# A change to a kernel

A Trainium2 kernel in Tile for eight cores. Each change is traced through the code before it is run; then its result is given, and at the end why.

## The inputs

From the reference program:

~~~python
D_MODEL = 1024
BATCH = 1
SEQ = 256
DEPTH = 2
N_EVEN = (DEPTH + 1) // 2
N_ODD = DEPTH // 2
D_FF = 2816
N_MOD = 9
EPS = 1e-6
ATT_HEADS = 4
ATT_QK_DIM = 64
ATT_V_DIM = 2 * ATT_QK_DIM
QK_COLS = ATT_HEADS * 2 * ATT_QK_DIM
ATT_WIDTH = ATT_HEADS * ATT_V_DIM
Q_BLOCK = 128
POOL_WINDOWS = (2, 4, 8, 16)
POOL_GROUPS = len(POOL_WINDOWS)
POOL_WIDTH = D_MODEL // 2
POOL_GROUP_DIM = POOL_WIDTH // POOL_GROUPS
AB_IN_WIDTH = 2 * QK_COLS + ATT_WIDTH + POOL_WIDTH
MIX_WIDTH = ATT_WIDTH + POOL_WIDTH
CONV_WIDTH = D_MODEL
CONV_K = 3
kernel_name = "hybrid_diffattn_pool_shortconv_macaron_adaln"
_drawn_inputs = setup_float32
def setup_float32(seed: int = 0) -> dict:
    key = jax.random.key(0)
    ks = jax.random.split(key, 24)
    f32 = jnp.float32
    def nrm(k, shape, scale):
        return jax.random.normal(k, shape, f32) * scale
    D = D_MODEL
    return {
        "x": nrm(ks[0], (BATCH, SEQ, D), 1.0),
        "c": nrm(ks[1], (BATCH, D), 1.0),
        "norm_g": 1.0 + nrm(ks[2], (DEPTH, 3, D), 0.05),
        "w_ada": nrm(ks[3], (DEPTH, D, N_MOD * D), D ** -0.5),
        "b_ada": nrm(ks[4], (DEPTH, N_MOD * D), 0.02),
        "ffn_wg": nrm(ks[5], (DEPTH, 2, D, D_FF), D ** -0.5),
        "ffn_wu": nrm(ks[6], (DEPTH, 2, D, D_FF), D ** -0.5),
        "ffn_wd": nrm(ks[7], (DEPTH, 2, D_FF, D), D_FF ** -0.5),
        "w_in_ab": nrm(ks[8], (N_EVEN, D, AB_IN_WIDTH), D ** -0.5),
        "qk_norm_g": 1.0 + nrm(ks[9], (N_EVEN, 2, ATT_QK_DIM), 0.05),
        "lambda_q1": nrm(ks[10], (N_EVEN, ATT_QK_DIM), 0.1),
        "lambda_k1": nrm(ks[11], (N_EVEN, ATT_QK_DIM), 0.1),
        "lambda_q2": nrm(ks[12], (N_EVEN, ATT_QK_DIM), 0.1),
        "lambda_k2": nrm(ks[13], (N_EVEN, ATT_QK_DIM), 0.1),
        "subln_g": 1.0 + nrm(ks[14], (N_EVEN, ATT_V_DIM), 0.05),
        "pool_w": nrm(ks[15], (N_EVEN, POOL_GROUPS, POOL_GROUP_DIM, POOL_GROUP_DIM), POOL_GROUP_DIM ** -0.5),
        "pool_scale": 1.0 + nrm(ks[16], (N_EVEN, POOL_WIDTH), 0.1),
        "w_out_ab": nrm(ks[17], (N_EVEN, MIX_WIDTH, D), MIX_WIDTH ** -0.5),
        "w_in_c": nrm(ks[18], (N_ODD, D, 3 * CONV_WIDTH), D ** -0.5),
        "conv_w": nrm(ks[19], (N_ODD, CONV_K, CONV_WIDTH), CONV_K ** -0.5),
        "w_out_c": nrm(ks[20], (N_ODD, CONV_WIDTH, D), CONV_WIDTH ** -0.5),
    }
def setup_float32(seed=0):
    import zlib
    import numpy as np
    out = dict(_drawn_inputs(seed))
    spreads = {}
    factors = {'qk_norm_g': 4.14, 'lambda_q1': 8.0, 'lambda_q2': 3.016, 'subln_g': 2.844}
    for name, (base, spread) in spreads.items():
        noise = np.random.default_rng([zlib.crc32(name.encode()), seed]).standard_normal(out[name].shape)
        drawn = base * np.exp(spread * noise) if base else spread * noise
        out[name] = __import__('jax').numpy.asarray(drawn.astype(out[name].dtype))
    for name, factor in factors.items():
        out[name] = (out[name] * factor).astype(out[name].dtype)
    return out
def setup_inputs():
    return {k: jnp.asarray(v).astype(jnp.bfloat16) for k, v in setup_float32(0).items()}
~~~

## The kernel

This version passes the check below. Parts that the changes do not touch are left out, as marked.

~~~python
import math
import numpy as np
import ml_dtypes
import concourse.bass as bass
from concourse import mybir
BF = mybir.dt.bfloat16
F32 = mybir.dt.float32
ALU = mybir.AluOpType
AF = mybir.ActivationFunctionType
AX = mybir.AxisListType
GROUPS = [list(range(8))]
ALL = ("core_a", "core_b", "hbm")
EPS = 1e-6
LAM_INIT = 0.8 - 0.6 * math.exp(-0.3 * 0)
NEG = -1e30
ENG = mybir.EngineType
C_MASK, C_MSA, C_MSB, C_MPB, C_BLK, C_STK, C_END = 0, 256, 320, 384, 448, 576, 640
def _const_tables():
    tab = np.zeros((8, 128, C_END), np.float32)
    p = np.arange(128)[:, None]
    for pid in range(8):
        h, j = pid // 2, pid % 2
# ... lines 23 to 48 left out
def kernel(tc, ins, outs):
# ... lines 50 to 54 left out
    with tc.sbuf_pool(name="wt", bufs=1) as W, tc.sbuf_pool(name="sb", bufs=2) as S, \
# ... lines 56 to 58 left out
        V, A, T, G = nc.vector, nc.scalar, nc.tensor, nc.gpsimd
# ... lines 60 to 62 left out
        bada = W.tile([18, 1024], BF, name="bada")
        pr1 = W.tile([32, 128], BF, name="pr1")
# ... lines 65 to 70 left out
        wa = [W.tile([128, 9216], BF, name=f"wa{l}") for l in range(2)]
        wg = {(l, f): W.tile([128, 8, 352], BF, name=f"wg{l}{f}") for l in range(2) for f in range(2)}
        wu = {(l, f): W.tile([128, 8, 352], BF, name=f"wu{l}{f}") for l in range(2) for f in range(2)}
        wd = {(l, f): W.tile([128, 3, 1024], BF, name=f"wd{l}{f}") for l in range(2) for f in range(2)}
        wqk = W.tile([128, 8, 2, 128], BF, name="wqk")
        wvu = W.tile([128, 8, 2, 128], BF, name="wvu")
        wpool = W.tile([128, 128], BF, name="wpool")
        woab = W.tile([128, 8, 128], BF, name="woab")
        wc = W.tile([128, 8, 3, 128], BF, name="wc")
        woc = W.tile([128, 8, 128], BF, name="woc")
        pieces = []
        def piece(us, out, in_, i=0):
            pieces.append((us, out, in_, i))
        def p_up(key, w, src):
            for q in range(4):
                piece(0.54, w[key][:, 2 * q:2 * q + 2, :],
                      ins[src][key[0], key[1], q * 256:q * 256 + 256].rearrange("(t p) n -> p t n", p=128))
        def p_dn(l, f):
            for k in range(3):
                rows = 128 if k < 2 else 96
                piece(0.78, wd[l, f][0:rows, k, :], ins["ffn_wd"][l, f, k * 128:k * 128 + rows])
        def p_ada(l, i0, i1):
            for i in range(i0, i1):
                piece(0.78, wa[l][:, i * 1024:i * 1024 + 1024],
                      ins["w_ada"][l, bass.ds(pid * 128, 128), i * 1024:i * 1024 + 1024], i)
# ... lines 96 to 100 left out
        def p_sq(dst, src):
            for q in range(2):
                piece(0.73, dst[:, 4 * q:4 * q + 4], src[:, 4 * q:4 * q + 4])
# ... lines 104 to 123 left out
        def feed(us, ev=None):
            bank[0] += us
            last[0] = ev
            while pieces and bank[0] > 0.3:
                t, out, in_, _ = pieces.pop(0)
                d = ld(out=out, in_=in_)
                if ev is not None:
                    tc.add_manual_dep(d.ins, ev.ins.name, sync_dep, reason="load pacing")
                bank[0] -= t
        def need(*tiles):
            def waiting():
                return any(p_[1].tensor is t_[:].tensor or p_[1].tensor.name == t_[:].tensor.name
                           for p_ in pieces for t_ in tiles)
            while waiting():
                feed(max(0.0, 0.31 - bank[0]), last[0])
        ad = A.dma_start
        c8 = W.tile([128, 8], BF, name="c8")
        ad(out=c8[:], in_=ins["c"].rearrange("o (p t) -> p (o t)", t=8))
        xr = W.tile([128, 2, 128], BF, name="xr")
        ad(out=xr[:], in_=ins["x"][0].rearrange("(b p) f -> p b f", p=128))
        idt = W.tile([128, 128], BF, name="idt")
        ad(out=idt[:], in_=id_d[:])
        pr2 = W.tile([32, 128], BF, name="pr2")
        V.memset(pr2[:], 0.0)
        w0c = W.tile([128, 8, 2, 128], BF, name="w0c")
# ... lines 149 to 154 left out
        ccol = W.tile([128, 1], BF, name="ccol")
        tab = W.tile([128, C_END], BF, name="tab")
# ... lines 157 to 159 left out
        def start_chain(n, ev=None):
            while len(chain) < n:
                t, out, in_, _ = pieces.pop(0)
                d = ld(out=out, in_=in_)
                if len(chain) >= 5:
                    tc.add_manual_dep(d.ins, chain[-4].ins.name, sync_dep, reason="load pacing")
                elif ev is not None:
                    tc.add_manual_dep(d.ins, ev.ins.name, sync_dep, reason="load pacing")
                chain.append(d)
        start_chain(2)
        def load_pr2():
            gd(out=pr2[0:3, :], in_=ins["conv_w"][0])
            gd(out=pr2[3:4, :], in_=ins["pool_scale"][:, :])
            gd(out=pr2[4:5, :], in_=ins["subln_g"][:, :])
            for s in range(2):
                gd(out=pr2[5:7, s * 64:s * 64 + 64], in_=ins["qk_norm_g"][0])
            for i, n in enumerate(("lambda_q1", "lambda_k1", "lambda_q2", "lambda_k2")):
                gd(out=pr2[7 + i:8 + i, 0:64], in_=ins[n][:, :])
        ident = idt[:]
        blk = tab[:, C_BLK:C_BLK + 128]
        wide = W.tile([128, 512], BF, name="wide")
        V.memset(wide[:], 1.0)
        ones = wide[:, 0:128]
        def warm(dst, n):
            d = dst.rearrange("p a b -> p (a b)") if len(dst.shape) == 3 else dst
            for _ in range(n):
                mm(d, ones, wide[:, 0:d.shape[1]], start=True, stop=True)
        negh = W.tile([128, 1], F32, name="negh")
        V.memset(negh[:], -0.5)
        epst = W.tile([128, 1], F32, name="epst")
        V.memset(epst[:], EPS)
        early = W.tile([128, 64], BF, name="early")
# ... lines 192 to 194 left out
        vbuf = W.tile([128, 258], BF, name="vbuf")
        V.memset(vbuf[:, 0:2], 0.0)
        coef = W.tile([128, 1], F32, name="coef")
        V.memset(coef[:], 1.0)
        class Exchange:
            def __init__(self, stream, dsts):
                self.cm = tc.collective(replica_groups=GROUPS, shared_outs=dsts, sems=len(dsts), stream=stream)
                self.cc, self.i = self.cm.__enter__(), 0
            def send(self, dst, src, kind, pattern):
                r = self.cc.sems[self.i]
                self.i += 1
                inc = self.cc.remote_dma_broadcast_einops(dst, src, remote_sem=r, **{kind: pattern})
                self.cc.wait_inc(r, inc, acquire=[dst])
                if self.i == len(self.cc.sems):
                    self.cm.__exit__(None, None, None)
        ex = [None]
        def allgather(dst, src):
            ex[0].send(dst, src, "repeat", "R p f -> S p R f")
        def alltoall(dst, src):
            ex[0].send(dst, src, "rearrange", "R p S f -> S p R f")
        def split(dst_hl, src):
            V.tensor_copy(dst_hl[0], src)
            V.tensor_tensor(dst_hl[1], src, dst_hl[0], ALU.subtract)
        spin = PU.tile([128, 512], F32, tag="u", name="spin")
        warm(spin[:], 6)
        cf = W.tile([128, 9], F32, name="cf")
        A.activation(cf[:, 0:8], c8[:], AF.Silu)
        chl = W.tile([128, 9, 2], BF, name="chl")
        split((chl[:, 0:8, 0], chl[:, 0:8, 1]), cf[:, 0:8])
        par = W.tile([128, 64], F32, name="par")
        identf = W.tile([128, 128], F32, name="identf")
        pt_ps = PM.tile([128, 32], BF, tag="m")
        x32 = W.tile([128, 2, 128], F32, name="x32")
        xps = [PM.tile([128, 128], BF, tag="m", name="xp") for hb in range(2)]
        for hb in range(2):
# ... lines 230 to 232 left out
        modv = [W.tile([128, 9], F32, name=f"modv{l}") for l in range(2)]
        avec, gvec, shv = {}, {}, {}
        def derive(l, i0, i1, tmp):
            def v0():
                V.tensor_tensor(modv[l][:, i0:i1], tmp, par[:, l * 9 + i0:l * 9 + i1], ALU.add)
            def v1():
                for s in range(3):
                    if i0 <= 3 * s + 2 < i1:
                        g = gvec[l, s] = W.tile([128, 1], F32, name=f"g{l}{s}")
                        V.tensor_scalar(g[:], modv[l][:, 3 * s + 2:3 * s + 3], 1.0 if s == 1 else 0.5, None, ALU.mult)
            def v15():
                for s in range(3):
                    if i0 <= 3 * s < i1:
                        v = shv[l, s] = W.tile([128, 2], BF, name=f"sh{l}{s}")
                        V.tensor_copy(v[:, 0:1], modv[l][:, 3 * s:3 * s + 1])
                for s in range(3):
                    if i0 <= 3 * s + 1 < i1:
                        a = avec[l, s] = W.tile([128, 1], F32, name=f"a{l}{s}")
                        V.scalar_tensor_tensor(a[:], modv[l][:, 3 * s + 1:3 * s + 2], 1.0,
                                               par[:, 18 + l * 3 + s:19 + l * 3 + s], ALU.add, ALU.mult)
                v2()
            def v2():
                for s in range(3):
                    if i0 <= 3 * s < i1:
                        v = shv[l, s]
                        V.tensor_tensor(v[:, 1:2], modv[l][:, 3 * s:3 * s + 1], v[:, 0:1], ALU.subtract)
            return [v0, v1, v15]
        def mods_mm(l, i0, i1):
            n = i1 - i0
            while any(p_[1].tensor.name == wa[l][:].tensor.name and p_[3] < i1 for p_ in pieces):
                feed(max(0.0, 0.31 - bank[0]), last[0])
            ps = PM.tile([128, 8, n, 2], F32, tag="m", name="mods")
            for i in range(n):
                for m in range(8):
                    col = (i0 + i) * 1024 + m * 128
                    mm(ps[:, m, i, :], wa[l][:, col:col + 128], chl[:, 8, :], start=True, stop=True)
            return ps
        def mods_pack(ps, dst, n):
            f = S.tile([128, 8, n], F32, tag=f"msum{n}", bufs=1, name="msum")
            V.tensor_reduce(f[:], ps[:], AX.X, ALU.add)
            V.tensor_copy(dst[:, :, 0:n], f[:])
            V.tensor_tensor(dst[:, :, n:2 * n], f[:], dst[:, :, 0:n], ALU.subtract)
        def mods_get(l, i0, i1, src):
            n = i1 - i0
            tmp = S.tile([128, n], F32, tag=f"mtmp{l}{i0}", bufs=1, name="mtmp")
            def v():
                V.tensor_reduce(tmp[:], src().rearrange("p s (z i) -> p i s z", z=2), AX.XY, ALU.add)
            return [v] + derive(l, i0, i1, tmp[:])
        ST = ("A", "B")
        class Half:
            pass
        nop = lambda: None
        hv = [Half(), Half()]
        for h_ in hv:
            h_.msg, h_.rn, h_.yq = None, [], []
        def open_ex(stream, what):
            dsts = []
            for w in what.split():
                if w[0] == "m":
                    dsts.append(mrcv[:])
                    continue
                h = hv["AB".index(w[1])]
                n = w[1]
                if w[0] == "r":
                    h.rn.append((S.tile([128, 8, 136], BF, tag="rcv" + n, name="rcv" + n), 128 + int(w[2:] or 0)))
                    dsts.append(h.rn[-1][0][:, :, 0:h.rn[-1][1]])
                elif w[0] == "y":
                    h.yq.append(S.tile([128, 8, 131], BF, tag="y" + n, name="y" + n))
                    dsts.append(h.yq[-1][:])
                else:
                    h.fin = S.tile([128, 8, 128], BF, tag="y" + n, name="fin" + n)
                    dsts.append(h.fin[:])
            ex[0] = Exchange(stream, dsts)
        def y_sq(hb):
            h = hv[hb]
            h.sq = S.tile([128, 128], BF, tag="sq", name="sq")
            A.activation(h.sq[:], x32[:, hb, :], AF.Square)
        def y_msg(hb, l, s, eng):
            h = hv[hb]
            if h.msg is None:
                h.msg = S.tile([128, 131], BF, tag=f"ymsg{hb}", name="ymsg")
            eng.tensor_copy(h.msg[:, 128:130], shv[l, s][:])
            return eng.tensor_scalar(h.msg[:, 0:128], x32[:, hb, :], avec[l, s][:], None, ALU.mult)
        def y_sum(hb):
            h = hv[hb]
            if h.msg is None:
                h.msg = S.tile([128, 131], BF, tag=f"ymsg{hb}", name="ymsg")
            sp = PM.tile([128, 1], F32, tag="m", name="sp")
            mm(sp[:], h.sq[:], ones[:, 0:1], start=True, stop=True)
            h.ssev = V.tensor_scalar(h.msg[:, 130:131], sp[:], 1.0 / 1024, EPS / 8, ALU.mult, ALU.add)
        def y_send(hb, us=1.5):
            h = hv[hb]
            h.yn = h.yq.pop(0)
            allgather(h.yn[:], h.msg[:])
            h.msg = None
            feed(us, h.ssev)
        def norm(hb):
            h = hv[hb]
            h.y = h.yn
            ss = S.tile([128, 1], F32, tag="ss")
            V.tensor_reduce(ss[:], h.y[:, :, 130], AX.X, ALU.add)
            h.rc = S.tile([128, 1], F32, tag=f"rc{hb}")
            nc.gpsimd.tensor_tensor(h.rc[:], ss[:], negh[:], ALU.pow)
        def norm_bcast(hb):
            h = hv[hb]
            rp = PM.tile([128, 128], F32, tag="m")
            mm(rp[:], h.rc[:].broadcast_to([128, 128]), identf[:], start=True, stop=True)
            h.rb = S.tile([128, 128], F32, tag=f"rb{hb}")
            A.copy(h.rb[:], rp[:])
        def rb2(hb, rows, n):
            return hv[hb].rb[0:rows].rearrange("p (o f) -> p o f", o=1).broadcast_to([rows, n, 128])
        bias_t = {(l, f): W.tile([128, 3, 2], F32, name=f"bu{l}{f}") for l in range(2) for f in range(2)}
        def up_mm(l, f, hb, mt, gi, alone=False):
            h = hv[hb]
            n = 130 if hb == 0 else 128
            rows = 128 if mt < 2 else 96
            if gi == 0:
                h.ps[mt] = PU.tile([128, 2, 132], F32, tag="u", name="ups")
            elif alone:
                h.ps[mt] = PM.tile([128, 2, 132], F32, tag="m", name="ups")
            w = (wg, wu)[gi][l, f]
            need(w)
            for k in range(8):
                mm(h.ps[mt][0:rows, 0 if alone else gi, 0:n], w[:, k, mt * 128:mt * 128 + rows], h.y[:, k, 0:n],
                   start=k == 0, stop=k == 7)
        def up_t(l, f, hb, mt, gi=None):
            h = hv[hb]
            rows = 128 if mt < 2 else 96
            b = bias_t[l, f]
            if gi != 1:
                h.t[mt] = S.tile([128, 2, 128], BF, tag="t", bufs=3, name="t")
                h.sg[mt] = S.tile([128, 128], BF, tag="sg", bufs=3, name="sg")
            t, ps = h.t[mt], h.ps[mt]
            def silu():
                A.activation(h.sg[mt][0:rows], t[0:rows, 0, :], AF.Silu, bias=b[0:rows, mt, 0:1])
            if gi is None:
                if hb == 0:
                    V.tensor_reduce(b[0:rows, mt, :], ps[0:rows, :, 128:130], AX.X, ALU.add)
                V.tensor_tensor(t[0:rows], ps[0:rows, :, 0:128], rb2(hb, rows, 2), ALU.mult)
                silu()
            else:
                if hb == 0:
                    V.tensor_reduce(b[0:rows, mt, gi:gi + 1], ps[0:rows, 0, 128:130], AX.X, ALU.add)
                V.tensor_tensor(t[0:rows, gi, :], ps[0:rows, 0, 0:128], h.rb[0:rows], ALU.mult)
                if gi == 0:
                    silu()
        def up_act(l, f, hb, mt):
            h = hv[hb]
            rows = 128 if mt < 2 else 96
            V.scalar_tensor_tensor(h.act[0:rows, mt, :], h.t[mt][0:rows, 1, :], bias_t[l, f][0:rows, mt, 1:2],
                                   h.sg[mt][0:rows], ALU.add, ALU.mult)
        def down(l, f, hb, mods=None, ysum=lambda: None, ysend=lambda: None, nxt=None, us=2.3, late=lambda: None, mods_late=False):
            h = hv[hb]
            w = wd[l, f]
            need(w)
            n = 2 * (mods[2] - mods[1]) if mods else 0
            snd = S.tile([128, 8, 136], BF, tag=f"snd{hb}")
            dn = [PD.tile([128, 4, 128], F32, tag=f"d{q}", name=f"d{q}") for q in range(2)]
            ysum()
            ysend()
            if mods and not mods_late:
                mp = mods_mm(*mods)
            for ks in ((0, 1), (2,)):
                for m in range(8):
                    for k in ks:
                        rows = 128 if k < 2 else 96
                        mm(dn[m // 4][:, m % 4, :], w[0:rows, k, m * 128:m * 128 + 128], h.act[0:rows, k, :],
                           start=k == 0 and m % 4 == 0, stop=k == 2, skip_group_check=True)
                if k == 1:
                    if mods_late:
                        mp = mods_mm(*mods)
                    up_t(l, f, hb, 2, 1)
                    up_act(l, f, hb, 2)
                    late()
                    if mods:
                        mods_pack(mp, snd[:, :, 128:128 + n], n // 2)
            V.tensor_copy(snd[:, 0:4, 0:128], dn[0][:])
            ev = A.copy(snd[:, 4:8, 0:128], dn[1][:])
            if nxt is not None:
                norm(nxt)
            h.rcv, w_ = h.rn.pop(0)
            assert w_ == 128 + n
            alltoall(h.rcv[:, :, 0:128 + n], snd[:, :, 0:128 + n])
            feed(us, ev)
        def update(l, s, hb, ps):
            V.scalar_tensor_tensor(x32[:, hb, :], ps, gvec[l, s][:], x32[:, hb, :], ALU.mult, ALU.add)
        def reduce(hb):
            h = hv[hb]
            h.ups = PM.tile([128, 512], F32, tag="m", name="rd")
            for r in range(8):
                mm(h.ups[:, 0:128], ident, h.rcv[:, r, 0:128], start=r == 0, stop=r == 7)
        def ffn_half(l, f, hb, red, upd, ym, ysum, ysend, opn, g_first=False, mods=None, get=(), hooks=(), nxt=None, us=2.3, late=lambda: None):
            h = hv[hb]
            h.ps, h.t, h.sg = [None] * 3, [None] * 3, [None] * 3
            h.act = S.tile([128, 3, 128], BF, tag=f"act{hb}")
            hooks, get = list(hooks) + [nop] * 4, list(get) + [nop] * 5
            if g_first:
                norm(hb)
                for mt in range(3):
                    up_mm(l, f, hb, mt, 0)
                norm_bcast(hb)
                hooks[0]()
                for mt in range(3):
                    if mt == 2:
                        up_t(l, f, hb, 2, 0)
                    up_mm(l, f, hb, mt, 1, mt == 2)
                    if mt < 2:
                        up_t(l, f, hb, mt)
                    if mt == 1:
                        up_act(l, f, hb, 0)
                up_act(l, f, hb, 1)
                down(l, f, hb, mods, nxt=nxt, us=us, mods_late=True)
                return
            up_mm(l, f, hb, 0, 0)
            hooks[0]()
            up_mm(l, f, hb, 0, 1)
            hooks[1]()
            norm_bcast(hb)
            hooks[3]()
            up_t(l, f, hb, 0)
            up_mm(l, f, hb, 1, 0)
            hooks[2]()
            up_mm(l, f, hb, 1, 1)
            get[0]()
            red()
            up_t(l, f, hb, 1)
            get[1]()
            up_act(l, f, hb, 0)
            get[2]()
            upd()
            up_act(l, f, hb, 1)
            up_mm(l, f, hb, 2, 0)
            up_t(l, f, hb, 2, 0)
            get[3]()
            ym()
            up_mm(l, f, hb, 2, 1, True)
            down(l, f, hb, mods, ysum, lambda: (ysend(), opn()), nxt, us, late)
        kt = W.tile([128, 2, 128], F32, name="kt")
        vt = W.tile([128, 2, 2, 128], BF, name="vt")
        bqk = W.tile([128, 2], F32, name="bqk")
        bv = W.tile([128, 1], F32, name="bv")
        lam1 = W.tile([128, 1], F32, name="lam1")
        lps = W.tile([128, 2], F32, name="lps")
        le = W.tile([128, 2], F32, name="le")
        gg = W.tile([128, 1], F32, name="gg")
        gs = W.tile([128, 1], F32, name="gs")
        def mix_params1():
            p2 = PM.tile([128, 32], BF, tag="m")
            T.transpose(p2[:], pr2[:], ident[0:32, 0:32])
            V.tensor_copy(par[:, 32:64], p2[:])
            pl = S.tile([128, 2], BF, tag="lam", bufs=1)
            lv = par[:, 39:43].rearrange("p (a b) -> p a b", b=2)
            V.tensor_tensor(pl[:], lv[:, :, 0], lv[:, :, 1], ALU.mult)
            V.tensor_tensor(gg[:], par[:, 37:38], par[:, 38:39], ALU.mult)
            V.tensor_scalar(gs[:], par[:, 36:37], 1.0 - LAM_INIT, None, ALU.mult)
            return pl
        def mix_params1b(pl):
            lp = PM.tile([128, 2], F32, tag="m")
            mm(lp[:], ones, pl[:], start=True, stop=True)
            V.tensor_copy(lps[:], lp[:])
        def mix_params2():
            A.preload_act_table_set("natural_log_exp_and_others")
            A.activation(le[:], lps[:], AF.Exp)
        def mix_params3():
            V.scalar_tensor_tensor(coef[64:128], le[64:128, 1:2], -LAM_INIT, le[64:128, 0:1], ALU.add, ALU.subtract)
            V.tensor_tensor(lam1[:], le[:, 1:2], le[:, 0:1], ALU.subtract)
            V.tensor_scalar(lam1[:], lam1[:], 1.0 - LAM_INIT, None, ALU.add)
        def rs_ln(ss_ps, n, cols, tag):
            lnv = S.tile([128, cols], F32, tag=f"ln{tag}", name="lnv")
            A.activation(lnv[:], ss_ps, AF.Ln, scale=1.0 / n, bias=epst[:])
            return lnv
        def rs_exp(lnv, cols, tag):
            r = S.tile([128, cols], F32, tag=f"rs{tag}", name="rsv")
            A.activation(r[:], lnv[:], AF.Exp, scale=-0.5)
            return r
        def ab_qk(hb, ci, k0=0, k1=8):
            h = hv[hb]
            n = 130 if hb == 0 else 128
            need(wqk, wvu, wpool, tab)
            if ci == 1 and k0 == 0:
                h.qk = PU.tile([128, 2, 132], F32, tag="u", name="qk")
                if hb == 0:
                    warm(h.qk[:], 2)
            for k in range(k0, k1):
                mm(h.qk[:, ci, 0:n], wqk[:, k, ci, :], h.y[:, k, 0:n], start=k == 0, stop=k == 7)
        def ab_vu(hb):
            h = hv[hb]
            h.vu = PU.tile([128, 256], F32, tag="u", name="vu")
            for k in range(8):
                mm(h.vu[:], h.y[:, k, 0:128], wvu[:, k].rearrange("p c n -> p (c n)"), start=k == 0, stop=k == 7)
        def ab_bias_mm():
            h = hv[0]
            h.bps = PM.tile([128, 2], F32, tag="m", name="bps")
            for k in range(8):
                mm(h.bps[:], wvu[:, k, 0, :], h.y[:, k, 128:130], start=k == 0, stop=k == 7)
        def ab_bias():
            V.tensor_reduce(bv[:], hv[0].bps[:], AX.X, ALU.add)
            V.tensor_tensor(bv[:], bv[:], lam1[:], ALU.mult)
        def ab_t(hb):
            h = hv[hb]
            if hb == 0:
                V.tensor_reduce(bqk[:], h.qk[:, :, 128:130], AX.X, ALU.add)
            t = h.qt = S.tile([128, 2, 128], F32, tag="qkt", name="qkt")
            feed((2.8, 0)[hb], V.tensor_tensor(t[:], h.qk[:, :, 0:128], rb2(hb, 128, 2), ALU.mult))
            h.sqk = S.tile([128, 192], BF, tag="sqk", name="sqk")
            h.tq = S.tile([128, 64], F32, tag="tq", name="tq")
            A.activation(h.sqk[:, 64:192], t[:, 1, :], AF.Square, bias=bqk[:, 1:2])
            V.tensor_scalar(h.tq[:], t[:, 0, bass.ds(j64, 64)], bqk[:, 0:1], None, ALU.add)
            A.activation(h.sqk[:, 0:64], h.tq[:], AF.Square)
        def ab_rs(hb, n):
            h = hv[hb]
            sp = fill("m", 192, n, "spq")
            mm(sp, blk, h.sqk[:], start=True, stop=True)
            h.rq = rs_exp(rs_ln(sp, 64, 192, "qk"), 192, "qk")
        def ab_qkn(hb):
            h = hv[hb]
            h.qh = S.tile([128, 64], F32, tag="qh", name="qh")
            V.scalar_tensor_tensor(kt[:, hb, :], h.qt[:, 1, :], bqk[:, 1:2], h.rq[:, 64:192], ALU.add, ALU.mult)
            V.scalar_tensor_tensor(h.qh[:], h.tq[:], gg[:], h.rq[:, 0:64], ALU.mult, ALU.mult)
        def ab_v(hb):
            h = hv[hb]
            V.tensor_scalar(vt[:, hb].rearrange("p c n -> p (c n)"), h.vu[:], h.rc[:], None, ALU.mult)
        def ab_sc(hb, n=0):
            h = hv[hb]
            nk = (hb + 1) * 128
            h.sc = fill("m", nk, n, "sc")
            ktf = kt[:].rearrange("p b n -> p (b n)")
            for s in range(2):
                rr = slice(64 * s, 64 * s + 64)
                mm(h.sc[rr, :], h.qh[rr, :], ktf[rr, 0:nk], start=True, stop=True)
        def ab_sm(hb):
            h = hv[hb]
            nk = (hb + 1) * 128
            sm = S.tile([128, nk], F32, tag=f"sm{hb}", name="sm")
            nmx = S.tile([128, 1], F32, tag="nmx", name="nmx")
            V.tensor_tensor_reduce(sm[:], h.sc, tab[:, C_MASK + 256 - nk:C_MASK + 256], -0.125, 3e38,
                                   ALU.add, ALU.min, nmx[:])
            h.pe = S.tile([128, nk], F32, tag=f"pe{hb}", name="pe")
            h.den = S.tile([128, 1], F32, tag=f"den{hb}", name="den")
            A.activation(h.pe[:], sm[:], AF.Exp, bias=nmx[:], scale=-1.0, accum_out=h.den[:])
        def ab_cm(hb):
            h = hv[hb]
            rd = S.tile([128, 1], F32, tag="rd", name="rden")
            V.reciprocal(rd[:], h.den[:])
            h.cm = S.tile([128, 64], F32, tag="cm", name="cm")
            ev = V.tensor_scalar(h.cm[:], tab[:, C_STK:C_STK + 64], rd[:], coef[:], ALU.mult, ALU.mult)
            feed((0.5, 0)[hb], ev)
        def ab_pool1(hb, n=0):
            h = hv[hb]
            h.omsg = S.tile([128, 128], BF, tag=f"omsg{hb}", name="omsg")
            h.dp = fill("m", 64, n, "dp")
            if hb == 0:
                mm(h.dp, vt[:, 0, 1, :], tab[:, C_MSA:C_MSA + 64], start=True, stop=True)
            else:
                mm(h.dp, vt[:, 0, 1, :], tab[:, C_MPB:C_MPB + 64], start=True, stop=False)
                mm(h.dp, vt[:, 1, 1, :], tab[:, C_MSB:C_MSB + 64], start=False, stop=True)
        def ab_pool2(hb):
            h = hv[hb]
            h.ds = S.tile([128, 64], BF, tag="ds", name="ds")
            V.tensor_copy(h.ds[:], h.dp)
        def ab_pool3(hb):
            h = hv[hb]
            h.pp = PM.tile([128, 64], F32, tag="m", name="pp")
            mm(h.pp[:], wpool[:], h.ds[:], start=True, stop=True)
        def ab_pool4(hb):
            h = hv[hb]
            V.tensor_scalar(h.omsg[:, 64:128], h.pp[:], par[:, 35:36], None, ALU.mult)
        def ab_wp(hb, n):
            h = hv[hb]
            wp = fill("m", 128, n, "wp").rearrange("p (a b) -> p a b", b=64)
            for b in range(hb + 1):
                mm(wp[:, b, :], h.pe[:, b * 128:b * 128 + 128], h.cm[:], start=True, stop=True)
            h.wt = S.tile([128, 2, 64], BF, tag="wt", name="wt")
            V.tensor_copy(h.wt[:, 0:hb + 1, :], wp[:, 0:hb + 1, :])
        def ab_op(hb):
            h = hv[hb]
            op = PM.tile([128, 64], F32, tag="m", name="op")
            for b in range(hb + 1):
                mm(op[:], vt[:, b, 0, :], h.wt[:, b, :], start=b == 0, stop=b == hb)
            h.so = S.tile([128, 64], BF, tag="so", name="so")
            A.activation(h.so[:], op[:], AF.Square, bias=bv[:])
            h.og = S.tile([128, 64], F32, tag="og", name="og")
            V.tensor_scalar(h.og[:], op[:], bv[:], gs[:], ALU.add, ALU.mult)
        def ab_sp2(hb):
            h = hv[hb]
            sp2 = PM.tile([128, 64], F32, tag="m", name="sp2")
            mm(sp2[:], ones, h.so[:], start=True, stop=True)
            h.lno = rs_ln(sp2[:], 128, 64, "o")
        def ab_omsg(hb, us):
            h = hv[hb]
            ro = rs_exp(h.lno, 64, "o")
            ev = V.tensor_tensor(h.omsg[:, 0:64], h.og[:], ro[:], ALU.mult)
            h.rcv = h.rn.pop(0)[0]
            allgather(h.rcv[:, :, 0:128], h.omsg[:])
            feed(us, ev)
        def ab_out2(hb):
            h = hv[hb]
            need(woab)
            h.ups = PM.tile([128, 512], F32, tag="m", name="rd")
            for k in range(8):
                part, hd = k // 4, k % 4
                mm(h.ups[:, 0:128], woab[:, k, :], h.rcv[:, 2 * hd:2 * hd + 2, part * 64:part * 64 + 64],
                   start=k == 0, stop=k == 7)
        bc = W.tile([128, 3], F32, name="bc")
        dcw = W.tile([128, 3, 128], BF, name="dcw")
        def c_params():
            for jj in range(3):
                V.tensor_scalar(dcw[:, jj, :], ident, par[:, 32 + jj:33 + jj], None, ALU.mult)
        def c_proj(hb):
            h = hv[hb]
            n = 130 if hb == 0 else 128
            need(wc)
            h.cps = []
            for gi, grp in enumerate(((1, 2), (0,))):
                ps = PU.tile([128, 2, 132], F32, tag="u", name="cps")
                if gi == 0:
                    warm(ps[:], 2)
                h.cps.append(ps)
                for q, ci in enumerate(grp):
                    for k in range(8):
                        mm(ps[:, q, 0:n], wc[:, k, ci, :], h.y[:, k, 0:n], start=k == 0, stop=k == 7)
                if gi == 0:
                    norm_bcast(hb)
        def c_t(hb, gi):
            h = hv[hb]
            ps, g0, ng = ((h.cps[0], 1, 2), (h.cps[1], 0, 1))[gi]
            if gi == 0:
                h.ct = S.tile([128, 3, 128], F32, tag="ct", name="ct")
            if hb == 0:
                V.tensor_reduce(bc[:, g0:g0 + ng], ps[:, 0:ng, 128:130], AX.X, ALU.add)
            V.tensor_tensor(h.ct[:, g0:g0 + ng, :], ps[:, 0:ng, 0:128], rb2(hb, 128, ng), ALU.mult)
            if gi == 0:
                h.xi = S.tile([128, 128], F32, tag="cxi", name="cxi")
                A.activation(h.xi[:], h.ct[:, 2, :], AF.Identity, bias=bc[:, 2:3])
        def c_v(hb):
            h = hv[hb]
            o = 2 + hb * 128
            V.scalar_tensor_tensor(vbuf[:, o:o + 128], h.ct[:, 1, :], bc[:, 1:2], h.xi[:], ALU.add, ALU.mult)
        def c_conv(hb):
            h = hv[hb]
            h.cv = PM.tile([128, 128], F32, tag="m", name="cv")
            o = hb * 128
            for jj in range(3):
                mm(h.cv[:], dcw[:, jj, :], vbuf[:, o + jj:o + jj + 128], start=jj == 0, stop=jj == 2)
        def c_omsg(hb):
            h = hv[hb]
            h.omsg = S.tile([128, 128], BF, tag=f"omsg{hb}", name="omsg")
            ev = V.scalar_tensor_tensor(h.omsg[:], h.ct[:, 0, :], bc[:, 0:1], h.cv[:], ALU.add, ALU.mult)
            h.rcv = h.rn.pop(0)[0]
            allgather(h.rcv[:, :, 0:128], h.omsg[:])
            feed(2.5, ev)
        def c_out(hb):
            h = hv[hb]
            h.ups = PM.tile([128, 512], F32, tag="m", name="rd")
            for k in range(8):
                need(woc)
                mm(h.ups[:, 0:128], woc[:, k, :], h.rcv[:, k, 0:128], start=k == 0, stop=k == 7)
        dgl = W.tile([128, 128], BF, name="dgl")
        def final(hb, n):
            h = hv[hb]
            ps = fill("m", 128, n, "fps")
            mm(ps, x32[:, hb, :], identf[:], start=True, stop=False)
            for r in range(8):
                mm(ps, h.rcv[:, r, 0:128], dgl[:], start=False, stop=r == 7)
            msg = S.tile([128, 128], BF, tag=f"omsg{hb}")
            V.tensor_copy(msg[:], ps)
            allgather(h.fin[:], msg[:])
            ld(out=outs[0][0, hb * 128:hb * 128 + 128, :], in_=h.fin[:].rearrange("p r f -> p (r f)"))
        class steps:
            def __init__(self, l, s, hb, mm_=reduce, eng=G):
                nl, ns = (l, s + 1) if s < 2 else (l + 1, 0)
                self.red = lambda: mm_(hb)
                def upd():
                    update(l, s, hb, hv[hb].ups[:, 0:128])
                    y_sq(hb)
                self.upd = upd
                self.ym = lambda: y_msg(hb, nl, ns, eng)
                self.ysum = lambda: y_sum(hb)
                self.ysend = lambda: y_send(hb)
            def all(self):
                return self.red, self.upd, self.ym, self.ysum, self.ysend
        def rget(l, i0, i1, hb):
            h = hv[hb]
            return mods_get(l, i0, i1, lambda: h.rcv[:, :, 128:128 + 2 * (i1 - i0)])
        mrcv = S.tile([128, 8, 8], BF, tag="mrcv", bufs=1)
        msnd = S.tile([128, 8, 8], BF, tag="msnd", bufs=1)
        def OE(stream, what):
            return lambda: open_ex(stream, what)
        def fill(tag, cols, n, name):
            t = PM.tile([128, 512], F32, tag=tag, name=name)
            warm(t[:], n)
            return t[:, 0:cols]
        open_ex("P", "yA yB")
        m0 = PU.tile([128, 2, 2], F32, tag="u")
        for hb in range(2):
            y_sq(hb)
        load_pr2()
        warm(spin[:], 2)
        for hb in range(2):
            y_sum(hb)
        T.transpose(pt_ps[:], pr1[:], ident[0:32, 0:32])
        V.tensor_copy(par[:, 0:32], pt_ps[:])
        for i in range(2):
            for t in range(8):
                mm(m0[:, i, :], w0c[:, t, i, :], chl[:, t, :], start=t == 0, stop=t == 7)
            if i == 0:
                warm(spin[:], 2)
        ms0 = S.tile([128, 2], F32, tag="ms0", bufs=1)
        V.tensor_reduce(ms0[:], m0[:], AX.X, ALU.add)
        for v in derive(0, 0, 2, ms0[:]):
            v()
        for hb in range(2):
            ev = y_msg(hb, 0, 0, V)
            if hb == 0:
                start_chain(23, ev)
            y_send(hb, 0)
        def h00():
            A.activation(cf[:, 8:9], ccol[:], AF.Silu)
            split((chl[:, 8:9, 0], chl[:, 8:9, 1]), cf[:, 8:9])
        warm(spin[:], 5)
        open_ex("Q", "rA6 yA")
        ffn_half(0, 0, 0, nop, nop, nop, nop, nop, nop, g_first=True, mods=(0, 2, 5), nxt=1, us=3.0, hooks=(h00,))
        pl_ = []
        def h01():
            pl_.append(mix_params1())
        def h02():
            mix_params1b(pl_[0])
        ffn_half(0, 0, 1, *steps(0, 0, 0).all(), OE("P", "rB yB m rA yA"), get=rget(0, 2, 5, 0), nxt=0, us=2.6, hooks=(h01, nop, h02), late=mix_params2)
        ab_qk(0, 1)
        ab_qk(0, 0)
        norm_bcast(0)
        ab_vu(0)
        ab_t(0)
        ab_bias_mm()
        mix_params3()
        ab_rs(0, 2)
        ab_bias()
        ab_v(0)
        sB = steps(0, 0, 1)
        sB.red()
        sB.upd()
        sB.ym()
        ab_qkn(0)
        ab_pool1(0)
        ab_sc(0, 2)
        sB.ysum()
        y_send(1, 2.7)
        ab_sm(0)
        ab_pool2(0)
        ab_pool3(0)
        mp = mods_mm(0, 5, 9)
        ab_cm(0)
        ab_pool4(0)
        norm(1)
        ab_wp(0, 2)
        mods_pack(mp, msnd[:], 4)
        alltoall(mrcv[:], msnd[:])
        ab_qk(1, 1, 0, 4)
        ab_op(0)
        ab_qk(1, 1, 4, 8)
        ab_sp2(0)
        ab_qk(1, 0)
        ab_omsg(0, 2.0)
        norm_bcast(1)
        ab_vu(1)
        ab_t(1)
        ab_v(1)
        ab_rs(1, 2)
        for v in mods_get(0, 5, 9, lambda: mrcv[:]):
            v()
        ab_qkn(1)
        sA = steps(0, 1, 0, ab_out2)
        sA.red()
        ab_sc(1)
        ab_pool1(1)
        sA.upd()
        sA.ym()
        sA.ysum()
        y_send(0, 2.0)
        open_ex("Q", "rB yB")
        ab_sm(1)
        ab_pool2(1)
        ab_pool3(1)
        ab_cm(1)
        ab_pool4(1)
        ab_wp(1, 2)
        norm(0)
        def h0():
            ab_op(1)
        def h1():
            ab_sp2(1)
            ab_omsg(1, 2.3)
        def h3():
            A.preload_act_table_set("silu_and_others")
        ffn_half(0, 1, 0, *steps(0, 1, 1, ab_out2).all(), OE("P", "rA6 yA"), mods=(1, 0, 3), hooks=(h0, h1, nop, h3), nxt=1)
        ffn_half(0, 1, 1, *steps(0, 2, 0).all(), OE("Q", "rB yB"), get=rget(1, 0, 3, 0), nxt=0)
        ffn_half(1, 0, 0, *steps(0, 2, 1).all(), OE("P", "rA4 yA"), mods=(1, 3, 5), nxt=1)
        ffn_half(1, 0, 1, *steps(1, 0, 0).all(), OE("Q", "rB8 rA yB yA"), mods=(1, 5, 9), get=rget(1, 3, 5, 0), nxt=0)
        c_proj(0)
        c_params()
        sB = steps(1, 0, 1)
        gB = rget(1, 5, 9, 1)
        c_t(0, 0)
        sB.red()
        c_t(0, 1)
        c_v(0)
        sB.upd()
        sB.ym()
        c_conv(0)
        sB.ysum()
        c_omsg(0)
        y_send(1, 2.0)
        for v in gB:
            v()
        V.tensor_scalar(dgl[:], ident, gvec[1, 2][:], None, ALU.mult)
        sA = steps(1, 1, 0, c_out)
        sA.red()
        sA.upd()
        sA.ym()
        sA.ysum()
        norm(1)
        c_proj(1)
        y_send(0, 2.0)
        open_ex("P", "rB yB")
        c_t(1, 0)
        c_t(1, 1)
        c_v(1)
        norm(0)
        def c1():
            c_conv(1)
            c_omsg(1)
        ffn_half(1, 1, 0, *steps(1, 1, 1, c_out).all(), OE("Q", "rA fA rB fB"), nxt=1, hooks=(c1,))
        ffn_half(1, 1, 1, lambda: final(0, 0), nop, nop, nop, nop, nop)
        final(1, 5)
        assert not pieces
~~~

## The check

Each version is built for the chip and then run in the instruction-level simulator with its race detector on. The run must end, and the outputs must be finite and agree with the reference within bounds. A version can fail by a data race, a semaphore race, a deadlock, NaN or inf, wrong values, a read of memory that it has not written, or a refusal by the build. The simulator fills memory that was never written with NaN and refuses most reads of bytes that still belong to an earlier tile. Tile gives a tile its slot at its first write; tiles of one tag take their slots in the order in which the code first writes them, while other ready work may be reordered; a deadlock over slots is found when the kernel is built. The race detector takes semaphore waits and drains, with what follows from them, as order. Queue order serves between TensorE's matmuls and transposes, except in the row-tile case below; on another engine it does not order a compute instruction's write after an earlier compute instruction's read, whatever the distance. It also counts as data races, when nothing orders them, two engines on one PSUM bank and 32-partition quadrant, reads included; two matmuls from different row tiles of one tiling mode into one bank and quadrant; and two Pool instructions in which different Q7 cores both read or both write the same 16 partitions, the cores being counted from each operand's start partition. A wait on an engine's compute instruction covers its earlier compute instructions. Most reads of SBUF or PSUM bytes last written under another tensor's name are refused, padding included.

## Change 1, to the kernel above

~~~diff
--- before.py
+++ after.py
@@ -399,15 +399,16 @@
                         mm(dn[m // 4][:, m % 4, :], w[0:rows, k, m * 128:m * 128 + 128], h.act[0:rows, k, :],
                            start=k == 0 and m % 4 == 0, stop=k == 2, skip_group_check=True)
                 if k == 1:
-                    if mods_late:
-                        mp = mods_mm(*mods)
                     up_t(l, f, hb, 2, 1)
                     up_act(l, f, hb, 2)
                     late()
-                    if mods:
+                    if mods and not mods_late:
                         mods_pack(mp, snd[:, :, 128:128 + n], n // 2)
             V.tensor_copy(snd[:, 0:4, 0:128], dn[0][:])
             ev = A.copy(snd[:, 4:8, 0:128], dn[1][:])
+            if mods_late:
+                mp = mods_mm(*mods)
+                mods_pack(mp, snd[:, :, 128:128 + n], n // 2)
             if nxt is not None:
                 norm(nxt)
             h.rcv, w_ = h.rn.pop(0)
@@ -460,11 +461,11 @@
             up_act(l, f, hb, 0)
             get[2]()
             upd()
+            get[3]()
+            ym()
             up_act(l, f, hb, 1)
             up_mm(l, f, hb, 2, 0)
             up_t(l, f, hb, 2, 0)
-            get[3]()
-            ym()
             up_mm(l, f, hb, 2, 1, True)
             down(l, f, hb, mods, ysum, lambda: (ysend(), opn()), nxt, us, late)
         kt = W.tile([128, 2, 128], F32, name="kt")
@@ -511,14 +512,13 @@
             need(wqk, wvu, wpool, tab)
             if ci == 1 and k0 == 0:
                 h.qk = PU.tile([128, 2, 132], F32, tag="u", name="qk")
-                if hb == 0:
-                    warm(h.qk[:], 2)
             for k in range(k0, k1):
                 mm(h.qk[:, ci, 0:n], wqk[:, k, ci, :], h.y[:, k, 0:n], start=k == 0, stop=k == 7)
-        def ab_vu(hb):
-            h = hv[hb]
-            h.vu = PU.tile([128, 256], F32, tag="u", name="vu")
-            for k in range(8):
+        def ab_vu(hb, k0=0, k1=8):
+            h = hv[hb]
+            if k0 == 0:
+                h.vu = PU.tile([128, 256], F32, tag="u", name="vu")
+            for k in range(k0, k1):
                 mm(h.vu[:], h.y[:, k, 0:128], wvu[:, k].rearrange("p c n -> p (c n)"), start=k == 0, stop=k == 7)
         def ab_bias_mm():
             h = hv[0]
@@ -533,7 +533,7 @@
             if hb == 0:
                 V.tensor_reduce(bqk[:], h.qk[:, :, 128:130], AX.X, ALU.add)
             t = h.qt = S.tile([128, 2, 128], F32, tag="qkt", name="qkt")
-            feed((2.8, 0)[hb], V.tensor_tensor(t[:], h.qk[:, :, 0:128], rb2(hb, 128, 2), ALU.mult))
+            V.tensor_tensor(t[:], h.qk[:, :, 0:128], rb2(hb, 128, 2), ALU.mult)
             h.sqk = S.tile([128, 192], BF, tag="sqk", name="sqk")
             h.tq = S.tile([128, 64], F32, tag="tq", name="tq")
             A.activation(h.sqk[:, 64:192], t[:, 1, :], AF.Square, bias=bqk[:, 1:2])
@@ -565,8 +565,9 @@
             nk = (hb + 1) * 128
             sm = S.tile([128, nk], F32, tag=f"sm{hb}", name="sm")
             nmx = S.tile([128, 1], F32, tag="nmx", name="nmx")
-            V.tensor_tensor_reduce(sm[:], h.sc, tab[:, C_MASK + 256 - nk:C_MASK + 256], -0.125, 3e38,
-                                   ALU.add, ALU.min, nmx[:])
+            ev = V.tensor_tensor_reduce(sm[:], h.sc, tab[:, C_MASK + 256 - nk:C_MASK + 256], -0.125, 3e38,
+                                        ALU.add, ALU.min, nmx[:])
+            feed((2.8, 0)[hb], ev)
             h.pe = S.tile([128, nk], F32, tag=f"pe{hb}", name="pe")
             h.den = S.tile([128, 1], F32, tag=f"den{hb}", name="den")
             A.activation(h.pe[:], sm[:], AF.Exp, bias=nmx[:], scale=-1.0, accum_out=h.den[:])
@@ -575,8 +576,7 @@
             rd = S.tile([128, 1], F32, tag="rd", name="rden")
             V.reciprocal(rd[:], h.den[:])
             h.cm = S.tile([128, 64], F32, tag="cm", name="cm")
-            ev = V.tensor_scalar(h.cm[:], tab[:, C_STK:C_STK + 64], rd[:], coef[:], ALU.mult, ALU.mult)
-            feed((0.5, 0)[hb], ev)
+            V.tensor_scalar(h.cm[:], tab[:, C_STK:C_STK + 64], rd[:], coef[:], ALU.mult, ALU.mult)
         def ab_pool1(hb, n=0):
             h = hv[hb]
             h.omsg = S.tile([128, 128], BF, tag=f"omsg{hb}", name="omsg")
@@ -617,11 +617,16 @@
             h = hv[hb]
             sp2 = PM.tile([128, 64], F32, tag="m", name="sp2")
             mm(sp2[:], ones, h.so[:], start=True, stop=True)
-            h.lno = rs_ln(sp2[:], 128, 64, "o")
+            if hb == 0:
+                h.ro = rs_exp(rs_ln(sp2[:], 128, 64, "o"), 64, "o")
+            else:
+                mo = S.tile([128, 64], F32, tag="mo", name="mo")
+                V.tensor_scalar(mo[:], sp2[:], 1.0 / 128, EPS, ALU.mult, ALU.add)
+                h.ro = S.tile([128, 64], F32, tag="rso", name="rsv")
+                G.tensor_tensor(h.ro[:], mo[:], negh[:].broadcast_to([128, 64]), ALU.pow)
         def ab_omsg(hb, us):
             h = hv[hb]
-            ro = rs_exp(h.lno, 64, "o")
-            ev = V.tensor_tensor(h.omsg[:, 0:64], h.og[:], ro[:], ALU.mult)
+            ev = V.tensor_tensor(h.omsg[:, 0:64], h.og[:], h.ro[:], ALU.mult)
             h.rcv = h.rn.pop(0)[0]
             allgather(h.rcv[:, :, 0:128], h.omsg[:])
             feed(us, ev)
@@ -638,21 +643,22 @@
         def c_params():
             for jj in range(3):
                 V.tensor_scalar(dcw[:, jj, :], ident, par[:, 32 + jj:33 + jj], None, ALU.mult)
-        def c_proj(hb):
+        def c_proj(hb, mid=nop):
             h = hv[hb]
             n = 130 if hb == 0 else 128
             need(wc)
             h.cps = []
             for gi, grp in enumerate(((1, 2), (0,))):
                 ps = PU.tile([128, 2, 132], F32, tag="u", name="cps")
-                if gi == 0:
-                    warm(ps[:], 2)
                 h.cps.append(ps)
                 for q, ci in enumerate(grp):
                     for k in range(8):
+                        if q == 1 and k == 4:
+                            norm_bcast(hb)
                         mm(ps[:, q, 0:n], wc[:, k, ci, :], h.y[:, k, 0:n], start=k == 0, stop=k == 7)
-                if gi == 0:
-                    norm_bcast(hb)
+                    if q == 0:
+                        mid()
+                        mid = nop
         def c_t(hb, gi):
             h = hv[hb]
             ps, g0, ng = ((h.cps[0], 1, 2), (h.cps[1], 0, 1))[gi]
@@ -757,102 +763,102 @@
             pl_.append(mix_params1())
         def h02():
             mix_params1b(pl_[0])
-        ffn_half(0, 0, 1, *steps(0, 0, 0).all(), OE("P", "rB yB m rA yA"), get=rget(0, 2, 5, 0), nxt=0, us=2.6, hooks=(h01, nop, h02), late=mix_params2)
+        ffn_half(0, 0, 1, *steps(0, 0, 0, eng=V).all(), OE("P", "rB yB m rA yA"), get=rget(0, 2, 5, 0), nxt=0, us=2.6, hooks=(h01, nop, h02), late=mix_params2)
         ab_qk(0, 1)
-        ab_qk(0, 0)
+        ab_qk(0, 0, 0, 4)
         norm_bcast(0)
+        ab_qk(0, 0, 4, 8)
         ab_vu(0)
+        ab_bias_mm()
         ab_t(0)
-        ab_bias_mm()
         mix_params3()
-        ab_rs(0, 2)
-        ab_bias()
-        ab_v(0)
         sB = steps(0, 0, 1)
         sB.red()
         sB.upd()
         sB.ym()
+        ab_rs(0, 0)
+        ab_bias()
+        ab_v(0)
+        sB.ysum()
+        y_send(1, 2.8)
         ab_qkn(0)
         ab_pool1(0)
         ab_sc(0, 2)
-        sB.ysum()
-        y_send(1, 2.7)
         ab_sm(0)
         ab_pool2(0)
+        norm(1)
+        ab_qk(1, 1)
         ab_pool3(0)
+        ab_qk(1, 0)
+        norm_bcast(1)
+        ab_cm(0)
+        ab_wp(0, 0)
         mp = mods_mm(0, 5, 9)
-        ab_cm(0)
         ab_pool4(0)
-        norm(1)
-        ab_wp(0, 2)
         mods_pack(mp, msnd[:], 4)
         alltoall(mrcv[:], msnd[:])
-        ab_qk(1, 1, 0, 4)
         ab_op(0)
-        ab_qk(1, 1, 4, 8)
+        ab_vu(1, 0, 4)
         ab_sp2(0)
-        ab_qk(1, 0)
+        ab_vu(1, 4, 8)
+        ab_t(1)
         ab_omsg(0, 2.0)
-        norm_bcast(1)
-        ab_vu(1)
-        ab_t(1)
         ab_v(1)
-        ab_rs(1, 2)
+        ab_rs(1, 0)
         for v in mods_get(0, 5, 9, lambda: mrcv[:]):
             v()
         ab_qkn(1)
-        sA = steps(0, 1, 0, ab_out2)
+        sA = steps(0, 1, 0, ab_out2, V)
         sA.red()
-        ab_sc(1)
         ab_pool1(1)
         sA.upd()
         sA.ym()
+        ab_pool2(1)
         sA.ysum()
         y_send(0, 2.0)
         open_ex("Q", "rB yB")
+        ab_sc(1)
         ab_sm(1)
-        ab_pool2(1)
         ab_pool3(1)
+        ab_pool4(1)
         ab_cm(1)
-        ab_pool4(1)
-        ab_wp(1, 2)
+        A.preload_act_table_set("silu_and_others")
         norm(0)
         def h0():
+            ab_wp(1, 0)
+        def h1():
             ab_op(1)
-        def h1():
+        def h2():
             ab_sp2(1)
             ab_omsg(1, 2.3)
-        def h3():
-            A.preload_act_table_set("silu_and_others")
-        ffn_half(0, 1, 0, *steps(0, 1, 1, ab_out2).all(), OE("P", "rA6 yA"), mods=(1, 0, 3), hooks=(h0, h1, nop, h3), nxt=1)
+        ffn_half(0, 1, 0, *steps(0, 1, 1, ab_out2).all(), OE("P", "rA6 yA"), mods=(1, 0, 3), hooks=(h0, h1, h2), nxt=1)
         ffn_half(0, 1, 1, *steps(0, 2, 0).all(), OE("Q", "rB yB"), get=rget(1, 0, 3, 0), nxt=0)
         ffn_half(1, 0, 0, *steps(0, 2, 1).all(), OE("P", "rA4 yA"), mods=(1, 3, 5), nxt=1)
         ffn_half(1, 0, 1, *steps(1, 0, 0).all(), OE("Q", "rB8 rA yB yA"), mods=(1, 5, 9), get=rget(1, 3, 5, 0), nxt=0)
         c_proj(0)
         c_params()
-        sB = steps(1, 0, 1)
+        sB = steps(1, 0, 1, eng=V)
         gB = rget(1, 5, 9, 1)
         c_t(0, 0)
         sB.red()
         c_t(0, 1)
         c_v(0)
         sB.upd()
+        c_conv(0)
+        c_omsg(0)
         sB.ym()
-        c_conv(0)
         sB.ysum()
-        c_omsg(0)
         y_send(1, 2.0)
         for v in gB:
             v()
         V.tensor_scalar(dgl[:], ident, gvec[1, 2][:], None, ALU.mult)
-        sA = steps(1, 1, 0, c_out)
+        sA = steps(1, 1, 0, c_out, V)
+        warm(spin[:], 5)
         sA.red()
         sA.upd()
         sA.ym()
-        sA.ysum()
-        norm(1)
-        c_proj(1)
-        y_send(0, 2.0)
+        hv[1].y = hv[1].yn
+        c_proj(1, lambda: (sA.ysum(), y_send(0, 2.0), norm(1)))
         open_ex("P", "rB yB")
         c_t(1, 0)
         c_t(1, 1)
~~~

### Trace

1. The diff, in order.
   - `down`: late `mods_mm`/`mods_pack` go after the two `snd` copies.
   - `ffn_half`: `get[3]`, `ym` rise above `up_act(1)`.
   - `ab_qk`: loses its warm matmuls; `ab_vu` gains `k0,k1`.
   - `ab_t`, `ab_cm`: lose `feed`; `ab_sm` gains it.
   - `ab_sp2`: stores `h.ro`; half B takes a Pool power through a new tag "mo".
   - `c_proj`: gains `mid`, moves `norm_bcast`, loses warm matmuls.
   - Main sequence: the AB block is reordered, some fill counts become 0, some `y_msg` calls move to V, the hooks and table preload change, `warm(spin[:], 5)` is added late, and `norm(1)` moves inside `c_proj(1)`.

2. Late mods. Only `g_first` passes `mods_late=True`, with mods=(0,2,5), so n in `down` is 6. `snd` columns 0:128 come from V (blocks 0..3) and A (blocks 4..7). `mods_pack` writes 128:131 and 131:134 by V. All are written before `alltoall(h.rcv[:, :, 0:128 + n], snd[:, :, 0:128 + n])`, which reads 0:134. `mp` is no longer read on the earlier path because of `if mods and not mods_late`. `chl[:, 8, :]` is written by `h00`, which runs before `down`. No byte is missing.

3. Does the raised `ym` read parameters too soon? `rget(0,2,5,0)` returns v, v0, v1, v15. `get[0..2]` run v, v0, v1, and `get[3]` runs v15, which makes `avec` and `shv`, still just before `ym`. `upd` needs `gvec[0,0]`, made by v1 at `get[2]`, ahead of it. `y_sum` still comes in `down`. Tile orders V and Pool accesses through these tiles.

4. Removed warms: was any of that PSUM read without its own write? `ab_qk` for half A writes 0:130 in both ci, and `ab_t` reads 0:128 and 128:130. `c_proj` with n=130 likewise. `fill` with n=0 does `warm(t[:], 0)`, which is nothing; `spq` writes all 192 columns that it returns. `wp` has 128 columns but for hb=0 only b=0 is written, and the read is `wp[:, 0:hb + 1, :]`, so 64 columns. Every read column has a matmul.

5. Split accumulations: can an inserted matmul clear bits? `ab_qk(0,0,0,4)`, `norm_bcast(0)`, `ab_qk(0,0,4,8)`: `norm_bcast` writes a PM tile, another bank, and the Trainium skill's PSUM page limits the clear to one bank. The `ci=1` group ends at k=7 before `ci=0` starts. `ab_vu(1,0,4)` starts with k=0 and continues at k=4 with start false; `ab_sp2(0)` between writes PM. In `c_proj` q=0 finishes before q=1 starts, and the calls between use other tiles. The sums survive.

6. `c_proj` loop. gi=0: q=0 k=0..7, `mid()`, then q=1 with `norm_bcast(hb)` before k=4. gi=1 has q=0 only, so `norm_bcast` runs once, and `mid` is already `nop`. For hb=1 the matmuls before `mid` read `h.y`, set by `hv[1].y = hv[1].yn`; `yn` was set by `y_send(1, 2.0)`. `norm(1)` in `mid` makes `h.rc` before `norm_bcast` reads it, and `c_t(1,0)` reads `rb` later. For hb=0, `nxt=0` in the preceding `down` supplied `rc`.

7. Exchange order. "rB yB m rA yA": `down` B, `y_send(1, 2.8)`, `alltoall(mrcv...)`, `ab_omsg(0)`, `y_send(0)`: same five. "rB yB": `h2` sends `omsg` B, `ysend` sends yB. "rB8 rA yB yA": `down` B, `c_omsg(0)`, `y_send(1)`, `y_send(0)` inside `mid`; the next `open_ex("P", "rB yB")` follows `c_proj(1)`. Each semaphore index meets the intended send.

8. AB data. `norm(1)` now precedes `ab_qk(1, 1)`, so `h.y` is the new message. `ab_cm(0)` precedes `ab_wp(0,0)`; `coef` is written in `mix_params3`, earlier. `ab_rs(1)` follows `ab_t(1)`. `ab_wp(1,0)` in `h0` reads `pe` and `cm` from before. `h2` runs at `hooks[2]`, before `red()`, so `ab_out2(1)` reads the new `h.rcv`. The silu preload follows the last Exp, in `ab_sm(1)`. Nothing is read too early.

9. Pool power. V reads `sp2` from PSUM and writes `mo` in SBUF; Pool reads `mo` and the `negh` broadcast, both in SBUF, and writes `h.ro`. No PSUM operand reaches Pool. All start at partition 0, so each Q7 core keeps its own 16 partitions. The value is (mean+EPS)^-0.5, matching Ln then Exp at -0.5. Tag "rso" keeps [128,64] F32.

10. Load pacing. `ab_sm`'s `ev` is a V instruction after `need(wqk, wvu, wpool, tab)`, so a load that waits for `ev` waits only on earlier loads. The fed amounts shrink slightly, but `need` and `mods_mm` pull whatever remains, so `assert not pieces` still holds for weights used by them. `need(woc)` sits in `c_out`, the rest likewise.

11. PM live tiles. New: `bps` with `rd`, then `bps` with `spq`: 2. `dp` with `sc`: 2. `pp` with `rp`, `wp` or `mods`: 2. The old order allowed `dp`, `sc`, `sp`: 3. In `down` without `mods_late` the alone tile, `sp` and `mods` are as before. No new pressure on "m".

12. `warm(spin[:], 5)` late: `spin` is a PU tile of tag "u" first written at the start. Its slot is freed only after its last access, now after the first `c_proj`. The PU count is in left-out lines. `g_first` holds three "u" tiles, so with three slots `ps[2]` would wait for `spin`'s release. Is that a cycle? The late matmuls read only `ones` and `wide`, written early, and write `spin`, which no instruction reads. They depend on no later "u" tile, only on earlier PE writes to `spin`. They are ready work, and `spin` was first written long before, so tag order does not bind them. The scheduler can issue them ahead and release the slot. No cycle of dependencies exists, but this rests on that reordering.

13. V for `y_msg`: `msg` columns 128:130 and 0:128 by V, 130 by V, one tile, read by the send. No two-PSUM operand appears.

14. Weighing: no operand, order or value fault was found. The riskiest access is the late `spin` write; it is closed by `mm(d, ones, wide[:, 0:d.shape[1]], start=True, stop=True)`, which depends on nothing late. A slot deadlock at the build is the remaining alternative. The forecast is a pass.

Verdict before the run: it passes the check (chance of passing: 73 in 100).

### Result

The version deadlocked.

~~~text
concourse.bass_interp.DeadlockException: Deadlock detected!
Tile ups_335 (needed by I-336, InstMatmult from kernel.py::356) is waiting for a slot of tag 'u' of pool 'pu' (bufs=3); all of that tag's slots are held by spin_173, ups_317, ups_326.
If the tiles on a line above must be live at the same time, raise bufs= for their tag or give some of them another tag.
Core 0, ins I-337, InstMatmult from kernel.py::356 deadlocked waiting for instruction I-336, InstMatmult from kernel.py::356 to start in instruction I-337
Core 0, ins I-338, InstMatmult from kernel.py::356 deadlocked waiting for instruction I-337, InstMatmult from kernel.py::356 to start in instruction I-338
Core 0, ins I-345, InstMatmult from kernel.py::339 deadlocked waiting for instruction I-343, InstMatmult from kernel.py::356 to start in instruction I-345
Core 0, ins I-347, InstTensorCopy from kernel.py::341 deadlocked waiting for instruction I-345, InstMatmult from kernel.py::339 to complete in instruction I-347
Core 0, ins I-348, InstActivation from kernel.py::756 deadlocked waiting for instruction I-347, InstTensorCopy from concourse/kernel
~~~

## Trying a fix

The message says that ups_335, needed by I-336 at line 356, gets no slot of tag 'u', whose three slots are held by spin_173, ups_317 and ups_326. In the first g_first ffn_half, up_mm with gi=0 opens three ups tiles; the first two still await their gi=1 matmuls and up_t, all after the third. With spin that makes four live tiles for three slots. The added late warm(spin[:], 5) sets it off: spin's last use moves from before that ffn_half to after c_proj(0). Step 12 saw the count but trusted reordering to free spin. The last message line is cut. A repair must end spin's life early and keep the five late matmuls: a fresh 'u' tile at their place does both, leaving pool 'pm' alone. No other early tile is reused so late.

~~~diff
--- before.py
+++ after.py
@@ -854,5 +854,6 @@
         V.tensor_scalar(dgl[:], ident, gvec[1, 2][:], None, ALU.mult)
         sA = steps(1, 1, 0, c_out, V)
-        warm(spin[:], 5)
+        spin2 = PU.tile([128, 512], F32, tag="u", name="spin2")
+        warm(spin2[:], 5)
         sA.red()
         sA.upd()
~~~

spin ends before the first ffn_half, so three ups tiles fit in three slots. The new tile joins two cps tiles, both already read by c_t, so at most three are live, and c_proj(1) takes slots as they fall free. Its output is never read, as with fill's warm matmuls. The remaining risk is a second fault in the reordered AB block that the build stop hid; counted by hand, tag 'm' stays at two or three. Chance of passing: 83 in 100.

The patched version passed the check.

The run confirms that a fresh "u" tile removes the deadlock and that the rest of the change passes; it was not run on a chip. The patch cures the fault for the check and keeps all five matmuls, which now wait for a free slot. `fill("m", 512, 5, "spin2")` might serve too. "No other early tile is reused so late" is false as worded: `idt` is, but holds no "u" slot. The name 'pm' is a guess at a left-out line.

## Why change 1 failed

The deciding rule is Tile's: a slot stays held until every access to its tile is done, however long the tile lies idle in between. The late matmuls come far behind the third `up_mm(l, f, hb, mt, 0)` in the code. The message also shows the matmul of `norm_bcast` (I-345) waiting for one of `up_mm` (I-343) to start, though they share no tile, so the late ones likely cannot pass the waiting one either; that ordering is inferred. Before the change, the `warm(spin[:], 5)` ahead of `open_ex("Q", "rA6 yA")` was the last use.

On a chip. The build stops while the instructions are being ordered, so no program exists and nothing reaches a chip.

The trace in hindsight. Step 12 went wrong. It found the held slot and the three "u" tiles of `g_first`, then dismissed the cycle with "The scheduler can issue them ahead and release the slot". That freedom was assumed, on the ground that `spin` "was first written long before, so tag order does not bind them". Reordering of ready work was not promised here.

Step 12 also left the slot count open, though it named the case of three slots, which is the one that holds. Step 14 then closed the `spin` write by the operands of the warm matmul alone, although readiness of operands says nothing of the queue ahead of it. The patched version leaves the matmuls at their late place and changes only the tile they write, so it was the long life of `spin` that stopped the build.

To carry over. When a change adds a late use of an early tile, take its slot as held over the whole span and count the tiles of that tag needed together in between. Do not close the cycle by supposing that the scheduler will hoist the late matmuls.
